# A change to a kernel

A Trainium2 kernel in Tile. Each change is traced through the code before it is run; then its result is given, and at the end why.

## The inputs

From the reference program:

~~~python
D_MODEL = 1024
BATCH = 1
SEQ = 1024
DEPTH = 2
GRID_W = 64
CTX_LEN = 256
EPS = 1e-6
POOL_WINDOWS = (2, 4, 8, 16)
POOL_GROUPS = len(POOL_WINDOWS)
POOL_GROUP_DIM = D_MODEL // 8
POOL_WIDTH = POOL_GROUPS * POOL_GROUP_DIM
SGU_HEADS = 4
SGU_HEAD_DIM = D_MODEL // 8
SGU_WIDTH = SGU_HEADS * SGU_HEAD_DIM
CHUNK = 128
AB_IN = 2 * POOL_WIDTH + 3 * SGU_WIDTH
AB_MIX = POOL_WIDTH + SGU_WIDTH
FNET_HEADS = 4
FNET_HEAD_DIM = D_MODEL // 8
FNET_WIDTH = FNET_HEADS * FNET_HEAD_DIM
MLA_HEADS = 8
QK_NOPE = 64
QK_ROPE = 32
V_DIM = 64
Q_LORA = D_MODEL // 4
KV_LORA = D_MODEL // 8
MLA_WIDTH = MLA_HEADS * V_DIM
CD_IN = 2 * FNET_WIDTH + Q_LORA + KV_LORA + QK_ROPE + MLA_WIDTH
CD_MIX = FNET_WIDTH + MLA_WIDTH
ROPE_AXIS = QK_ROPE // 2
ROPE_BASE = 10000.0
Q_BLOCK = 128
ALPHA = (2 * DEPTH) ** 0.25
BETA = (8 * DEPTH) ** -0.25
N_EVEN = (DEPTH + 1) // 2
N_ODD = DEPTH // 2
kernel_name = "hybrid_pool_sgu_fnet_mla_diffusion_block"
~~~

The reference program's inputs, by name, type and shape:

~~~text
x: float32 [1, 1024, 1024]
c: float32 [1, 1024]
ctx: float32 [1, 256, 1024]
c_ctx: float32 [1024]
ab_w_mod: float32 [1, 1024, 3072]
ab_b_mod: float32 [1, 3072]
ab_w_in: float32 [1, 1024, 2560]
ab_pool_w: float32 [1, 4, 128, 128]
ab_pool_scale: float32 [1, 512]
ab_sgu_w: float32 [1, 4, 128, 128]
ab_sgu_b: float32 [1, 4, 128]
ab_w_out: float32 [1, 1024, 1024]
ab_ln_g: float32 [1, 1024]
ab_ln_b: float32 [1, 1024]
cd_w_mod: float32 [1, 1024, 3072]
cd_b_mod: float32 [1, 3072]
cd_w_in: float32 [1, 1024, 1952]
cd_fnet_w: float32 [1, 512, 512]
cd_q_norm: float32 [1, 256]
cd_kv_norm: float32 [1, 128]
cd_w_q_up: float32 [1, 256, 768]
cd_w_kv_up: float32 [1, 128, 1024]
cd_w_out: float32 [1, 1024, 1024]
cd_ln_g: float32 [1, 1024]
cd_ln_b: float32 [1, 1024]
~~~

## The kernel

This version passes the check below. Parts that the changes do not touch are left out, as marked.

~~~python
import math
from contextlib import ExitStack
import numpy as np
import concourse.bass as bass
import concourse.tile as tile
from concourse import mybir
from concourse.masks import make_identity
F32 = mybir.dt.float32
F32R = mybir.dt.float32r
AF = mybir.ActivationFunctionType
ALU = mybir.AluOpType
AX = mybir.AxisListType
PSUM = bass.MemoryType.PSUM
DRAM = bass.MemoryType.DRAM
P = 128
D = 1024
S = 1024
C = 256
T = S + C
NT = T // P
NL = S // P
KT = D // P
EPS = 1e-6
ALPHA = 4 ** 0.25
WINDOWS = (2, 4, 8, 16)
HEADS = 8
ROPE = 32
NOPE = 64
VD = 64
DK = NOPE + ROPE
SCALE = DK ** -0.5
GRID_W = 64
R_C, R_CC, R_PS, R_G0, R_B0, R_BM0, R_BM1, R_QN, R_KN, R_ALL = 0, 8, 16, 20, 28, 36, 60, 84, 86, 87
def _f(ap):
    return ap.bitcast(F32)
def hybrid_block(tc, A):
    nc = tc.nc
    ctx = ExitStack()
    with ctx:
        _body(nc, tc, A, ctx)
def _body(nc, tc, A, ctx):
    def pool(name, bufs=1, side=None, space=None, stack=ctx):
        kw = {}
        if side:
            kw["side"] = side
        if space is not None:
            kw["space"] = space
        return stack.enter_context(tc.tile_pool(name=name, bufs=bufs, **kw))
    psums, st_ps = [], [ExitStack()]
    psums.append(pool("psum", space=PSUM, stack=st_ps[0]))
    def next_psum(name):
        st_ps[0].close()
        st_ps[0] = ctx.enter_context(ExitStack())
        psums.append(pool(name, space=PSUM, stack=st_ps[0]))
    con = pool("con")
    TR = (0, 5, 3, 5)
    def ps_mm(name, shape=(P, 512)):
        return psums[-1].tile(list(shape), F32, tag="mm", name=name, bufs=3)
    def ps_tr(name, shape=(P, 512)):
        return psums[-1].tile(list(shape), F32, tag="tr", name=name, bufs=TR[len(psums)])
    wp = pool("wp", bufs=2)
    keep = pool("keep")
    dram = pool("dram", space=DRAM)
    xn_d = dram.tile([S, D], F32, name="xn_d")
    ident = con.tile([P, P], F32, name="ident")
    make_identity(nc, ident)
    cols = con.tile([P, R_ALL], F32, name="cols")
    gate1_d = dram.tile([1, D], F32, name="gate1_d")
    def slot(pl, k, shape, dt, name):
        return pl.tile(shape, dt, tag=f"s{k}", name=name)
    def split(dH, dL, src, h="v", l="p"):
        if h == "v":
            nc.vector.tensor_copy(dH, src)
        else:
            nc.scalar.copy(dH, src)
        if l == "p":
            nc.gpsimd.tensor_sub(dL, src, _f(dH))
        else:
            nc.vector.tensor_sub(dL, src, _f(dH))
    class Weights:
        def __init__(self):
            self.order, self.state = [], {}
        def add(self, name, src, nk, n, dst=None, eng=None):
            self.order.append(name)
            self.state[name] = dict(src=src, nk=nk, n=n, dst=dst, eng=eng, todo=None)
        def fetch(self, name, lag=0.0, step=3.0, dst=None):
            w = self.state[name]
            if w["todo"] is not None:
                return
            nk, n = w["nk"], w["n"]
            if dst is None:
                h = wp.tile([P, 2048], F32R, tag="wH", name="wH_" + name)
                l = wp.tile([P, 2048], F32R, tag="wL", name="wL_" + name)
            else:
                h, l = dst
            h = h[:, :nk * n].rearrange("p (k n) -> p k n", k=nk)
            l = l[:, :nk * n].rearrange("p (k n) -> p k n", k=nk)
            w["hl"], w["todo"] = (h, l), []
            per = max(1, min(nk, 1024 // n))
            eng = w["eng"] or ("v", "p")
            for i, k0 in enumerate(range(0, nk, per)):
                kk = min(per, nk - k0)
                def step_fn(i=i, k0=k0, kk=kk):
                    split(h[:, k0:k0 + kk, :], l[:, k0:k0 + kk, :], w["raw"][i], eng[0], eng[1])
                def dma_fn(i=i, k0=k0, kk=kk):
                    raw = wp.tile([P, 1024], F32, tag="raw", name=f"raw_{name}_{k0}", bufs=3)
                    rv = raw[:, :kk * n].rearrange("p (k n) -> p k n", k=kk)
                    nc.sync.dma_start(out=rv, in_=w["src"][:, k0:k0 + kk, :])
                    w.setdefault("raw", {})[i] = rv
                w["todo"].append([dma_fn, step_fn, 0])
            for i, it in enumerate(w["todo"]):
                if i < 2:
                    self._go(it, 1)
                defer(lag + i * step, lambda it=it, i=i: (self._go(it, 2), i + 2 < len(w["todo"]) and
                                                         self._go(w["todo"][i + 2], 1)))
        @staticmethod
        def _go(it, upto):
            while it[2] < upto:
                it[it[2]]()
                it[2] += 1
        def use(self, name, ahead=True, lag=4.0, step=3.0):
            self.fetch(name)
            for it in self.state[name]["todo"]:
                self._go(it, 2)
            i = self.order.index(name)
            if ahead and i + 1 < len(self.order):
                self.fetch(self.order[i + 1], lag, step)
            return self.state[name]["hl"]
    W = Weights()
    def w_cols(w, c0, n):
        return w[:, c0:c0 + n].rearrange("(k p) n -> p k n", p=P)
    clock = [0.0]
    queue = []
    busy = [False]
    def defer(dt, fn):
        queue.append((clock[0] + dt, fn))
        queue.sort(key=lambda q: q[0])
    def tick(upto=None):
        if busy[0]:
            return
        busy[0] = True
        while queue and queue[0][0] <= (clock[0] if upto is None else upto):
            queue.pop(0)[1]()
        busy[0] = False
    def flush():
        tick(1e18)
    def spread(fns, dt, lag=0.0):
        for i, fn in enumerate(fns):
            defer(lag + i * dt, fn)
    def mm3(out, terms):
        width = 1
        for d_ in out.shape[1:]:
            width *= d_
        n = 3 * len(terms)
        i = 0
        for aH, aL, bH, bL in terms:
            for a, b in ((aH, bH), (aH, bL), (aL, bH)):
                nc.tensor.matmul(out, lhsT=a, rhs=b, start=(i == 0), stop=(i == n - 1))
                i += 1
            clock[0] += 3 * max(0.107, width * 0.000422)
            if i < n:
                tick()
    def rsqrt(sp, v, n, name, bias=EPS):
        s = sp.tile([P, n], F32, tag="rs_s", name="rs_s" + name, bufs=2)
        e = sp.tile([P, n], F32, tag="rs_e", name="rs_e" + name, bufs=2)
        r = sp.tile([P, n], F32, tag="rs_r", name="rs_r" + name, bufs=2)
        t = sp.tile([P, n], F32, tag="rs_t", name="rs_t" + name, bufs=2)
        nc.vector.tensor_scalar(e, v, 1.0, bias, op0=ALU.mult, op1=ALU.add)
        nc.scalar.activation(s, e, AF.Sqrt)
        nc.vector.reciprocal(r, s)
        nc.vector.tensor_mul(t, r, r)
        nc.vector.tensor_mul(t, t, e)
# ... lines 173 to 177 left out
    rows = ld.tile([R_ALL, P], F32, name="rows")
# ... lines 179 to 186 left out
    ones = hp.tile([P, P], F32, name="ones")
    nc.gpsimd.memset(ones, 1.0)
    tb = hp.tile([P, 8], F32, name="tb")
    scv = hp.tile([P, 2, KT], F32, name="scv")
    mod0 = hp.tile([P, 16, 2], F32, name="mod0")
    mod1 = hp.tile([P, 16, 2], F32, name="mod1")
# ... lines 193 to 207 left out
    mrow = ld.tile([2, 2048], F32, name="mrow")
# ... lines 209 to 216 left out
    def build_block(xs, sc_of, sh_of, hl, name):
        def step(kp):
            pt = ps_tr(f"pt{name}_{kp}", (P, 2, 256))
            for kk in range(2):
                for i in range(2):
                    k = 2 * kp + kk
                    nc.tensor.transpose(pt[:, kk, i * P:(i + 1) * P], xs[i][:, k * P:(k + 1) * P], ident)
            clock[0] += 0.44
            h32 = hp.tile([P, 2, 256], F32, tag="h32", name=f"h32{name}_{kp}", bufs=2)
            for kk in range(2):
                k = 2 * kp + kk
                nc.scalar.activation(h32[:, kk, :], pt[:, kk, :], AF.Identity, bias=sh_of(k), scale=sc_of(k))
            split(hl[:, 0, 2 * kp:2 * kp + 2, :], hl[:, 1, 2 * kp:2 * kp + 2, :], h32, "v", "p" if kp % 2 else "v")
# ... lines 230 to 241 left out
        hl = slot(keep if b in (0, 1) else var, b, [P, 2, KT, 256], F32R, f"h0_{b}")
        cnd = 0 if b < 4 else 1
        steps.append(build_block(xs, lambda k, cnd=cnd: mod0[:, 8 + k, cnd:cnd + 1],
                                 lambda k, cnd=cnd: mod0[:, k, cnd:cnd + 1], hl, f"a{b}"))
# ... lines 246 to 253 left out
    Y = [s_.rearrange("p (t k c) -> p t k c", t=4, k=KT) for s_ in S567]
    spare = S567[2][:, 2048:4096]
    gate0 = spare.rearrange("p (a d) -> p a d", a=2)
    def y_of(seg, k):
        return Y[seg][:, 0:(4 if seg < 2 else 2), k, :]
    SEG = ((0, 512), (512, 512), (1024, 256))
    def t_group(wh, wl, hs, evac, segs=(0, 1, 2)):
        for sg in segs:
            n = SEG[sg][1]
            for j in range(2):
                ps = ps_mm("ps_mm")
                for bb in range(n // 256):
                    h = hs[2 * sg + bb]
                    mm3(ps[:, bb * 256:(bb + 1) * 256],
                        [(wh[:, k, j * P:(j + 1) * P], wl[:, k, j * P:(j + 1) * P], h[:, 0, k, :], h[:, 1, k, :])
                         for k in range(KT)])
                evac(sg, j, ps[:, :n])
                tick()
# ... lines 272 to 276 left out
    def aux(src, nk, n, h, l, name):
        raw = wp.tile([P, 1024], F32, tag="raw", name="raw_" + name, bufs=3)
        rv = raw[:, :nk * n].rearrange("p (k n) -> p k n", k=nk)
        nc.sync.dma_start(out=rv, in_=src)
        split(h, l, raw[:, :nk * n], "v", "p")
    def weighted(w, c0, cnds, acc, name, done):
        def step(k):
            raw = wp.tile([P, 1024], F32, tag="raw", name=f"rawm{name}{k}", bufs=3)
            nc.sync.dma_start(out=raw, in_=w[k * P:(k + 1) * P, c0:c0 + 1024])
            def add():
                for i, cn in enumerate(cnds):
                    s = scv[:, cn, k:k + 1]
                    for q in range(2):
# ... lines 290 to 295 left out
                        else:
                            tmp = hp.tile([P, 512], F32, tag="h32", name="tmp", bufs=2)
# ... lines 298 to 303 left out
    def gate_rows(b, cnds, dst, name):
        def done(acc):
            out = dst
            if out is None:
                out = wp.tile([P, 1024], F32, tag="raw", name="gate1", bufs=3).rearrange("p (a d) -> p a d", a=1)
            br = wp.tile([P, D], F32, tag="raw", name="br" + name, bufs=3)
# ... lines 310 to 320 left out
    def mod_cols(q):
        def done(acc):
            ps = ps_tr("ps_t1", (P, 8, 2))
            def one(i, j):
                nc.tensor.matmul(ps[:, j, i:i + 1], lhsT=acc(i, slice(j * P, (j + 1) * P)), rhs=ones[:, 0:1],
                                 start=True, stop=True)
                clock[0] += 0.21
            spread([lambda i=i, j=j: one(i, j) for i in range(2) for j in range(8)] + [lambda: mod_add(q, ps)], 1.4)
        return done
    def mod_add(q, ps):
        m = mod1[:, q * 8:(q + 1) * 8, :]
        for c2 in range(2):
            nc.vector.tensor_add(m[:, :, c2], ps[:, :, c2], cols[:, R_BM1 + 8 * q:R_BM1 + 8 * q + 8])
        if q == 1:
            fold()
    def fold():
        nc.vector.tensor_scalar(mod1[:, 8:16, :], mod1[:, 8:16, :], 1.0, 1.0, op0=ALU.mult, op1=ALU.add)
        for c2 in range(2):
            nc.vector.tensor_mul(tb, mod1[:, 8:16, c2], cols[:, R_B0:R_B0 + 8])
            nc.vector.tensor_add(mod1[:, 0:8, c2], mod1[:, 0:8, c2], tb)
            nc.vector.tensor_mul(mod1[:, 8:16, c2], mod1[:, 8:16, c2], cols[:, R_G0:R_G0 + 8])
    def acc_in(slab):
        def acc(i, c):
            h, o = c.start // 512, c.start % 512
            a0 = (2 * i + h) * D + 512 + o
            return slab[:, a0:a0 + c.stop - c.start]
        return acc
# ... lines 348 to 353 left out
    pwH = pp.tile([P, 4 * P], F32R, name="pwH")
    pwL = pp.tile([P, 4 * P], F32R, name="pwL")
    ec = pp.tile([P, 4, 32], F32, name="ec")
    nc.gpsimd.dma_start(out=ec, in_=A["edge"].partition_broadcast(P))
    PADW = 8 + S + 8 + C + 8
    OFF = (8, 8 + 512, 8 + S + 8)
    half_done = set()
    def pool_sums(g, a):
        cur, m = a, 0
        for lv in range(g + 1):
            nx = pp.tile([P, PADW], F32, tag="S", name=f"S{g}{lv}", bufs=2)
# ... lines 365 to 370 left out
        for q, e0 in enumerate((8, S, 8 + S + 8, 8 + S + C)):
            nc.gpsimd.tensor_mul(cur[:, e0:e0 + 8], cur[:, e0:e0 + 8], ec[:, g, q * 8:(q + 1) * 8])
        return cur
    def pool_diff(g, a, cur, sg):
        n, o = SEG[sg][1], OFF[sg]
        d32 = spare[:, PADW:PADW + 512]
        dH = pp.tile([P, 512], F32R, tag="dH", name="dH")
        dL = pp.tile([P, 512], F32R, tag="dL", name="dL")
        nc.vector.scalar_tensor_tensor(d32[:, :n], cur[:, o:o + n], 1.0 / WINDOWS[g], a[:, o:o + n],
                                       op0=ALU.mult, op1=ALU.subtract)
        split(dH[:, :n], dL[:, :n], d32[:, :n], "s", "v")
        defer(4.0, lambda: pool_mix(g, sg, dH, dL))
    def pool_mix(g, sg, dH, dL):
        n = SEG[sg][1]
        ps = ps_tr("ps_p")
        mm3(ps[:, :n], [(pwH[:, g * P:(g + 1) * P], pwL[:, g * P:(g + 1) * P], dH[:, :n], dL[:, :n])])
        y, pv, sc = y_of(sg, g), ps[:, :n].rearrange("p (t c) -> p t c", c=P), cols[:, R_PS + g:R_PS + g + 1]
        if (sg, g) in half_done:
            nc.vector.scalar_tensor_tensor(y, pv, sc, y, op0=ALU.mult, op1=ALU.mult)
        else:
            nc.scalar.activation(y, pv, AF.Copy, scale=sc)
        half_done.add((sg, g))
    def pool_group(g, a, lag, step):
        cur = pool_sums(g, a)
        spread([lambda sg=sg: pool_diff(g, a, cur, sg) for sg in range(3)], step, lag)
    for ch in (1, 0):
# ... lines 397 to 399 left out
        pads = [pp.tile([P, PADW], F32, tag="pad", name=f"pad{ch}"), spare[:, 0:PADW]]
        for pd in pads:
            for a0 in (0, 8 + S, PADW - 8):
                nc.gpsimd.memset(pd[:, a0:a0 + 8], 0.0)
        def ev_a(sg, j, ps, pads=pads):
            nc.scalar.copy(pads[j][:, OFF[sg]:OFF[sg] + SEG[sg][1]], ps)
        t_group(wh, wl, h0, ev_a)
# ... lines 407 to 409 left out
        def ev_ga(sg, j, ps, ch=ch):
            g = 2 * ch + j
            y, pv, n = y_of(sg, g), ps.rearrange("p (t c) -> p t c", c=P), SEG[sg][1]
            if (sg, g) in half_done:
                sl = hp.tile([P, 512], F32, tag="h32", name="slg", bufs=2)[:, :n]
                nc.scalar.activation(sl, ps, AF.Silu)
                nc.vector.tensor_mul(y, sl.rearrange("p (t c) -> p t c", c=P), y)
            else:
                nc.scalar.activation(y, pv, AF.Silu)
            half_done.add((sg, g))
# ... lines 420 to 424 left out
    wsH = sv.tile([P, 4 * P], F32R, name="wsH")
    wsL = sv.tile([P, 4 * P], F32R, name="wsL")
    bsb = sv.tile([P, 4, P], F32, name="bsb")
    aux(A["ab_sgu_wT"], 4, P, wsH, wsL, "ws")
    nc.gpsimd.dma_start(out=bsb, in_=A["ab_sgu_b"].partition_broadcast(P))
    def v_norm(ch, t, vr):
        mv = sv.tile([P, 4, 2], F32, tag="mv", name="mv", bufs=2)
        for j in range(4):
            bs = sv.tile([P, 6], F32, tag="bs", name="bs", bufs=4)
# ... lines 434 to 436 left out
        vH = sv.tile([P, 512], F32R, tag="vH", name="vH", bufs=3)
        vL = sv.tile([P, 512], F32R, tag="vL", name="vL", bufs=3)
# ... lines 439 to 444 left out
    def v_gate(ch, t, vH, vL):
        pf = ps_tr("pf", (P, 2, P))
        for j in range(2):
            hd = 2 * ch + j
            mm3(pf[:, j, :], [(vH[:, j * P:(j + 1) * P], vL[:, j * P:(j + 1) * P],
                               wsH[:, hd * P:(hd + 1) * P], wsL[:, hd * P:(hd + 1) * P])])
        nc.vector.tensor_add(Y[t // 4][:, t % 4, 4 + 2 * ch:6 + 2 * ch, :], pf, bsb[:, 2 * ch:2 * ch + 2, :])
    for ch in range(2):
        wh, wl = W.use(f"v{ch}")
        for t in range(NT):
# ... lines 455 to 458 left out
            if t % 2 == 0:
                vr = hp.tile([P, 512], F32, tag="h32", name="vr", bufs=2)
# ... lines 461 to 464 left out
    for ch in range(2):
        wh, wl = W.use(f"u{ch}")
        def ev_u(sg, j, ps, ch=ch):
            y = y_of(sg, 4 + 2 * ch + j)
            nc.vector.tensor_mul(y, ps.rearrange("p (t c) -> p t c", c=P), y)
        t_group(wh, wl, h0, ev_u)
    for ch in range(2):
        wh, wl = W.use(f"gb{ch}")
        def ev_g(sg, j, ps, ch=ch):
            y = y_of(sg, 4 + 2 * ch + j)
            sl = hp.tile([P, 512], F32, tag="h32", name="sl", bufs=2)
            n = SEG[sg][1]
            nc.scalar.activation(sl[:, :n], ps, AF.Silu)
            nc.vector.tensor_mul(y, sl[:, :n].rearrange("p (t c) -> p t c", c=P), y)
# ... lines 479 to 503 left out
    def y_split(t):
        yhl = lp.tile([P, 2, KT, P], F32R, tag="yhl", name=f"yhl{t}", bufs=2)
        split(yhl[:, 0], yhl[:, 1], Y[t // 4][:, t % 4], "v", "p" if t else "v")
        return yhl
    def y_mm(ps, yhl, n):
        wh, wl = wo[n]
        mm3(ps[:, (n % 2) * 256:(n % 2 + 1) * 256],
            [(yhl[:, 0, k, :], yhl[:, 1, k, :], wh[:, k, :], wl[:, k, :]) for k in range(KT)])
    def residual(r, bs, ps, q, gate, res):
        c = slice(q * 512, (q + 1) * 512)
        nc.vector.tensor_mul(r[:, c], ps, gate[:, c])
        nc.vector.scalar_tensor_tensor(r[:, c], res[:, c], ALPHA, r[:, c], op0=ALU.mult, op1=ALU.add)
        nc.vector.bn_stats(bs[:, q, :], r[:, c])
    def row_norm(sp, r, bs, name):
        mv = sp.tile([P, 2], F32, tag="mv", name="mv" + name, bufs=2)
        nc.vector.bn_aggr(mv, bs.rearrange("p a b -> p (a b)"))
        rs = rsqrt(sp, mv[:, 1:2], 1, name)
        nb = sp.tile([P, 1], F32, tag="nb", name="nb" + name, bufs=2)
        nc.vector.tensor_scalar(nb, mv[:, 0:1], rs, -1.0, op0=ALU.mult, op1=ALU.mult)
        return rs, nb
# ... lines 524 to 526 left out
        nc.scalar.activation(r, r, AF.Identity, bias=nb, scale=rs)
# ... lines 528 to 540 left out
    for t in range(NT):
# ... lines 542 to 556 left out
        xt = wp.tile([P, D], F32, tag="raw", name=f"xr{t}", bufs=3)
        nc.sync.dma_start(out=xt, in_=src)
        r = S567[t // 4][:, (t % 4) * D:(t % 4 + 1) * D]
        bs = lp.tile([P, 2, 6], F32, tag="bs", name=f"bs{t}", bufs=2)
# ... lines 561 to 577 left out
    cH = slot(keep, 0, [P, 2 * S + T], F32R, "cH")
    keep2 = pool("keep2", stack=st_k)
    cL = keep2.tile([P, 2 * S + T], F32R, name="cL")
    krn = keep2.tile([P, NT, ROPE], F32, name="krn")
    st_lq, st4 = ExitStack(), ExitStack()
    lq = pool("lq", stack=st_lq)
    def c_post(t, ps, ss):
        lat = t < NL
        rs = rsqrt(lq, ss, 2, "q")
        z = lq.tile([P, 384], F32, tag="z", name="z", bufs=2)
        if lat:
            nc.vector.tensor_scalar(z[:, 0:256], ps[:, 0:256], rs[:, 0:1], None, op0=ALU.mult)
        nc.vector.tensor_scalar(z[:, 256:384], ps[:, 256:384], rs[:, 1:2], None, op0=ALU.mult)
        nc.vector.tensor_copy(krn[:, t, :], ps[:, 384:416])
        defer(2.0, lambda: c_turn(t, z))
    def c_turn(t, z):
        lat = t < NL
        js = range(0 if lat else 2, 3)
        pt = ps_tr("pt_c", (P, 3, P))
# ... lines 597 to 599 left out
        zt = lq.tile([P, 3, P], F32, tag="zt", name="zt", bufs=2)
# ... lines 601 to 608 left out
    for t in range(NT):
# ... lines 610 to 613 left out
        ps = ps_mm("ps_c")
        mm3(ps[:, c0:416], [(h[:, 0, k, o:o + P], h[:, 1, k, o:o + P], halves[k // 4][0][:, k % 4, c0:416],
                             halves[k // 4][1][:, k % 4, c0:416]) for k in range(KT)])
        ss = lq.tile([P, 2], F32, tag="ss", name="ss", bufs=2)
        sq = lq.tile([P, 256], F32, tag="sq", name="sq", bufs=1)
# ... lines 619 to 625 left out
    def rope_k():
        ktab = lq.tile([P, 2, NL, ROPE], F32, name="ktab")
        nc.gpsimd.dma_start(out=ktab, in_=A["ropeN"])
        t1 = lq.tile([P, NL, ROPE], F32, name="t1")
        t2 = lq.tile([P, NL, ROPE], F32, name="t2")
        nc.vector.tensor_mul(t1, krn[:, 0:NL, :], ktab[:, 0])
        for ax in range(2):
            for hf in range(2):
                d0, s0 = ax * 16 + hf * 8, ax * 16 + (1 - hf) * 8
                nc.vector.tensor_mul(t2[:, :, d0:d0 + 8], krn[:, 0:NL, s0:s0 + 8], ktab[:, 1, :, d0:d0 + 8])
        nc.vector.tensor_add(krn[:, 0:NL, :], t1, t2)
    defer(6.0, rope_k)
    acc1 = lq.tile([P, D], F32, name="acc1")
    spread(weighted(wm1, 2048, (0,), lambda i, c: acc1[:, c], "g1", gate_rows(A["cd_b_mod"], (0,), None, "g1")), 3.8, 1.0)
    X = slot(var, 7, [P, NL, 512], F32, "X")
# ... lines 641 to 656 left out
    def fold_x(hd, dst):
        c = slice(hd * P, (hd + 1) * P)
        xm = fp.tile([P, 1024], F32, tag="xm", name="xm")
        xpp = fp.tile([P, 4, P], F32, tag="xpp", name="xpp")
        m3 = xm.rearrange("p (t c) -> p t c", c=P)
        nc.gpsimd.tensor_sub(m3[:, 0:4], X[:, 0:4, c], X[:, 4:8, c])
        nc.gpsimd.tensor_add(xpp, X[:, 0:4, c], X[:, 4:8, c])
        nc.gpsimd.tensor_add(m3[:, 4:6], xpp[:, 0:2], xpp[:, 2:4])
        nc.gpsimd.tensor_sub(m3[:, 6:8], xpp[:, 0:2], xpp[:, 2:4])
        split(dst[:, 0], dst[:, 1], xm, "s", "p")
        xh_of[hd] = dst
    defer(8.0, lambda: fold_x(0, fp.tile([P, 2, 1024], F32R, name="xh0")))
    for dst, nm in ((fg, "fg"), (dg, "dg")):
        for ch in range(2):
            wh, wl = W.use(f"{nm}{ch}")
            def ev_s(sg, j, ps, dst=dst, ch=ch):
                nc.scalar.activation(dst[:, 2 * ch + j, sg * 512:(sg + 1) * 512], ps, AF.Silu)
            t_group(wh, wl, h1, ev_s, (0, 1))
    flush()
    k1H, k1L = W.use("k1", lag=0.0, step=0.0)
    k2H, k2L = W.use("k2", ahead=False)
    YT = [slot(var, 2 + pr, [P, 2, 2, S], F32R, f"YT{pr}") for pr in range(2)]
    xs4 = slot(var, 4, [P, 2, 2, 1024], F32R, "xs4")
    uv = slot(var, 5, [P, 2, 2, 1024], F32R, "uv")
    def stage1(hd):
        xh = xh_of[hd]
        def xt_(hl, i):
            return xh[:, hl, i * P:(i + 1) * P]
        po = ps_mm("po")
        mm3(po, [(xt_(0, i), xt_(1, i), k1H[:, i, :], k1L[:, i, :]) for i in range(4)])
        pe = ps_mm("pe")
        mm3(pe[:, 0:256], [(xt_(0, 4 + i), xt_(1, 4 + i), k2H[:, i, :], k2L[:, i, :]) for i in range(2)])
        mm3(pe[:, 256:512], [(xt_(0, 6 + i), xt_(1, 6 + i), k2H[:, 2 + i, :], k2L[:, 2 + i, :]) for i in range(2)])
        uvh = uv[:, hd % 2]
        po3 = po.rearrange("p (v n) -> p v n", v=2)
# ... lines 692 to 695 left out
        u5 = fp.tile([P, 2], F32, tag="u5", name="u5", bufs=2)
        for e in range(2):
            nc.vector.tensor_copy(u5[:, e:e + 1], pe[:, 128:129])
        nc.scalar.copy(odd[0], po3)
        nc.vector.tensor_sub(odd[1], po3, _f(odd[0]))
        nc.scalar.copy(even[0], pe4)
        for v in range(2):
            nc.vector.tensor_sub(even[1][:, v], pe4[:, v], _f(even[0][:, v]))
        for i in range(2):
            nc.vector.tensor_scalar(uvh[:, i, 768:769], u5[:, 0:1], 0.0, 0.0, op0=ALU.mult, op1=ALU.mult)
        u5r = fp.tile([P, 2, 2], F32R, tag="u5r", name="u5r", bufs=2)
        split(u5r[:, 0, :], u5r[:, 1, :], u5, "v", "v")
        return uvh, u5r
    def stage2(hd, uvh, u5r):
        cs = lambda hl, v: (k2H, k2L)[hl][:, 4, v * P:(v + 1) * P]
        pP = ps_tr("pP")
        pQ = ps_tr("pQ")
        p5 = ps_tr("p5", (P, 2))
        mm3(pQ, [(cs(0, 1), cs(1, 1), uvh[:, 0, 512:1024], uvh[:, 1, 512:1024])])
        mm3(pP, [(cs(0, 0), cs(1, 0), uvh[:, 0, 0:512], uvh[:, 1, 0:512])])
        mm3(p5, [(cs(0, 0), cs(1, 0), u5r[:, 0, :], u5r[:, 1, :])])
        qs = fp.tile([P, 512], F32, tag="xpp", name="qs")
        nc.scalar.copy(qs, pQ)
        y = fp.tile([P, S], F32, tag="xm", name="y")
        nc.vector.tensor_sub(y[:, 1:512:2], pP[:, 0:256], qs[:, 0:256])
        nc.vector.tensor_add(y[:, 1023:512:-2], pP[:, 0:256], qs[:, 0:256])
        nc.vector.tensor_sub(y[:, 0:512:4], pP[:, 256:384], qs[:, 256:384])
        nc.vector.tensor_add(y[:, 1020:512:-4], pP[:, 257:384], qs[:, 257:384])
        nc.vector.tensor_sub(y[:, 2:512:4], pP[:, 384:512], qs[:, 384:512])
        nc.vector.tensor_add(y[:, 1022:512:-4], pP[:, 384:512], qs[:, 384:512])
        nc.vector.tensor_copy(y[:, 512:513], p5[:, 0:1])
        yt = YT[hd // 2]
        split(yt[:, hd % 2, 0], yt[:, hd % 2, 1], y, "s", "p")
    fold_x(1, xs4[:, 1])
    mid = {}
    for hd in range(5):
# ... lines 732 to 738 left out
    for ot in range(4):
        for q in range(2):
            ps = ps_mm("ps_y")
            s = slice(q * 512, (q + 1) * 512)
            mm3(ps, [(fwH[:, i, ot * P:(ot + 1) * P], fwL[:, i, ot * P:(ot + 1) * P],
                      YT[i // 2][:, i % 2, 0, s], YT[i // 2][:, i % 2, 1, s]) for i in range(4)])
            nc.vector.tensor_mul(fg[:, ot, s], ps, fg[:, ot, s])
# ... lines 746 to 750 left out
    st5 = ExitStack()
    ap_ = pool("ap", side="right", stack=st5)
    wqH, wqL = W.use("wq", lag=0.0, step=0.0)
    wkH, wkL = W.use("wk", ahead=False)
    kT = [ap_.tile([DK, 2, T], F32R, name=f"kT{i}") for i in range(2)]
    tab = ap_.tile([P, S], F32, name="tab")
    nc.gpsimd.dma_start(out=tab[NOPE:DK], in_=A["ropeT"][:, 0, :])
    nc.gpsimd.dma_start(out=tab[DK:P], in_=A["ropeT"][:, 1, :])
    krp = [ap_.tile([P, 256], F32, tag=f"{nm}", name="krp", bufs=1) for nm in ("o", "qsw")]
    ckH = cH[:, 2 * S:2 * S + T]
    ckL = cL[:, 2 * S:2 * S + T]
    for i in range(2):
        nc.vector.memset(krp[i][:, 0:DK], 0.0)
    for t in range(NT):
        nc.vector.tensor_copy(krp[t % 2][:, NOPE:DK], krn[:, t, :])
        pt = ps_tr("pt_k")
        nc.tensor.transpose(pt[:DK, :P], krp[t % 2][:, 0:DK], ident)
        s = slice(t * P, (t + 1) * P)
        for i in range(2):
            nc.scalar.copy(kT[i][NOPE:DK, 0, s], pt[NOPE:DK, :P])
        nc.vector.tensor_sub(kT[0][NOPE:DK, 1, s], pt[NOPE:DK, :P], _f(kT[0][NOPE:DK, 0, s]))
        nc.vector.tensor_sub(kT[1][NOPE:DK, 1, s], pt[NOPE:DK, :P], _f(kT[1][NOPE:DK, 0, s]))
    qT_of, V_of, P_of, mx_of = {}, {}, {}, {}
    def k_piece(hd, sg):
        a0, n = SEG[sg]
        pk = ps_tr("pk")
        cw = slice(hd * NOPE, (hd + 1) * NOPE)
        mm3(pk[0:NOPE, :n], [(wkH[:, 0, cw], wkL[:, 0, cw], ckH[:, a0:a0 + n], ckL[:, a0:a0 + n])])
        kt = kT[hd % 2]
        nc.scalar.copy(kt[0:NOPE, 0, a0:a0 + n], pk[0:NOPE, :n])
        nc.vector.tensor_sub(kt[0:NOPE, 1, a0:a0 + n], pk[0:NOPE, :n], _f(kt[0:NOPE, 0, a0:a0 + n]))
    def q_piece(hd, qq):
        if hd not in qT_of:
            qT_of[hd] = ap_.tile([DK, 2, S], F32R, tag="qT", name=f"qT{hd}", bufs=2)
        qT = qT_of[hd]
        s = slice(qq * 256, (qq + 1) * 256)
        pq = ps_tr("pq")[:, 0:256]
        cw = slice(hd * P, (hd + 1) * P)
        mm3(pq, [(wqH[:, k, cw], wqL[:, k, cw], cH[:, k * S + qq * 256:k * S + qq * 256 + 256],
                  cL[:, k * S + qq * 256:k * S + qq * 256 + 256]) for k in range(2)])
        q32 = ap_.tile([P, 256], F32, tag="q32", name="q32", bufs=1)
        qs = ap_.tile([P, 256], F32, tag="qsw", name="qsw", bufs=1)
        nc.scalar.activation(q32, pq, AF.Copy, scale=SCALE)
        nc.vector.tensor_mul(qs[NOPE:DK], q32[DK:P], tab[DK:P, s])
        nc.gpsimd.tensor_mul(q32[NOPE:DK], q32[NOPE:DK], tab[NOPE:DK, s])
        nc.gpsimd.tensor_add(q32[NOPE:DK], q32[NOPE:DK], qs[NOPE:DK])
        split(qT[:, 0, s], qT[:, 1, s], q32[0:DK], "s", "p")
    def v_piece(pr, t):
        if pr not in V_of:
            V_of[pr] = ap_.tile([P, NT, 2, 2, VD], F32R, tag="V", name=f"V{pr}", bufs=2)
        V = V_of[pr]
        pv = ps_tr("pv")[:, 0:P]
        ts_ = slice(t * P, (t + 1) * P)
        cw = slice(512 + pr * P, 512 + (pr + 1) * P)
        mm3(pv, [(ckH[:, ts_], ckL[:, ts_], wkH[:, 0, cw], wkL[:, 0, cw])])
        pv3 = pv.rearrange("p (h d) -> p h d", d=VD)
        nc.scalar.copy(V[:, t, :, 0, :], pv3)
        nc.vector.tensor_sub(V[:, t, :, 1, :], pv3, _f(V[:, t, :, 0, :]))
    def s_piece(i, j):
        hd, qt = i // NL, i % NL
        qT, kt = qT_of[hd], kT[hd % 2]
        k0, n = SEG[j]
        qs_ = slice(qt * P, (qt + 1) * P)
        if j == 0:
            mx_of[i] = ap_.tile([P, 10], F32, tag="mx", name="mx", bufs=4), []
        mx, sc = mx_of[i]
        if j < 2:
            sc.append(psums[-1].tile([P, 512 + 512 * j], F32, tag=f"s{j}", name=f"s{j}", bufs=2 - j))
        ps = sc[0][:, :] if j == 0 else sc[1][:, (j - 1) * 512:(j - 1) * 512 + n]
        mm3(ps, [(qT[:, 0, qs_], qT[:, 1, qs_], kt[:, 0, k0:k0 + n], kt[:, 1, k0:k0 + n])])
        if j == 0:
            nc.vector.tensor_reduce(out=mx[:, 0:1], in_=ps, axis=AX.X, op=ALU.max)
        if j < 2:
            return
        nc.vector.tensor_reduce(out=mx[:, 1:2], in_=sc[1][:, 0:768], axis=AX.X, op=ALU.max)
        nc.vector.tensor_reduce(out=mx[:, 3:4], in_=mx[:, 0:2], axis=AX.X, op=ALU.max, negate=True)
        p32 = ap_.tile([P, T], F32, tag="p32", name=f"p32_{i}", bufs=5)
        for e, (e0, en) in ((1, (512, 768)), (0, (0, 512))):
            nc.scalar.activation(p32[:, e0:e0 + en], sc[e][:, :en], AF.Exp, bias=mx[:, 3:4], scale=1.0,
                                 accum_out=mx[:, 4 + e:5 + e])
        nc.vector.tensor_reduce(out=mx[:, 7:8], in_=mx[:, 4:6], axis=AX.X, op=ALU.add)
        nc.vector.reciprocal(mx[:, 8:9], mx[:, 7:8])
        nc.gpsimd.tensor_scalar(p32, p32, mx[:, 8:9], 1.0, op0=ALU.mult, op1=ALU.mult)
        P_of[i] = p32
    pT_of, av_of = {}, {}
    def t_piece(B, kp):
        pt = ps_tr("pt_p")
        for kk in range(2):
            for i in range(2):
                k = 2 * kp + kk
                nc.tensor.transpose(pt[:, kk * 256 + i * P:kk * 256 + (i + 1) * P],
                                    P_of[2 * B + i][:, k * P:(k + 1) * P], ident)
        pT = ap_.tile([P, 2, 512], F32R, tag="pT", name="pT", bufs=3)
        nc.scalar.copy(pT[:, 0, :], pt)
        nc.vector.tensor_sub(pT[:, 1, :], pt, _f(pT[:, 0, :]))
        pT_of[B, kp] = pT
    def a_piece(B, kp):
        hd, qb = B // 4, B % 4
        if kp == 0:
            av_of[B] = psums[-1].tile([P, 256], F32, tag="av", name="av", bufs=1)
        av = av_of[B]
        pT = pT_of.pop((B, kp))
        for kk in range(2):
            k = 2 * kp + kk
            vv = V_of[hd // 2][:, k, hd % 2].rearrange("p a d -> p (a d)")
            for hl in (1, 0):
                nc.tensor.matmul(av, lhsT=vv, rhs=pT[:, hl, kk * 256:(kk + 1) * 256],
                                 start=(k == 0 and hl == 1), stop=(k == NT - 1 and hl == 0))
        if kp < NT // 2 - 1:
            return
        o = ap_.tile([P, 256], F32, tag="o", name="o", bufs=1)
        lo, hi = (slice(0, 64), slice(64, 128)) if hd % 2 == 0 else (slice(64, 128), slice(0, 64))
        nc.scalar.copy(o[lo], av[hi])
        nc.vector.tensor_add(o[lo], av[lo], o[lo])
        dv = dg[lo, hd // 2, qb * 256:(qb + 1) * 256]
        nc.gpsimd.tensor_mul(dv, dv, o[lo])
    NB = HEADS * 4
    LEAD = 4
    LAG = 2
    ORDER = "TSXATSXATSSXATSXATSXA"
    for sg in range(3):
        k_piece(0, sg)
    for qq in range(4):
        q_piece(0, qq)
    for i in range(LEAD):
        for j in range(3):
            s_piece(i, j)
        for t in range(i * 3, min(NT, i * 3 + 3)):
            v_piece(0, t)
    behind = []
    for B in range(NB):
        hd, qb = B // 4, B % 4
        extra = {}
        if hd + 1 < HEADS:
            n_ = hd + 1
            if qb == 0:
                extra = {0: (k_piece, n_, 0), 1: (k_piece, n_, 1), 2: (k_piece, n_, 2), 3: (q_piece, n_, 0),
                         4: (q_piece, n_, 1)}
            elif qb == 1:
                extra = {0: (q_piece, n_, 2), 2: (q_piece, n_, 3)}
            elif hd < HEADS - 2:
                v0 = 5 * (hd % 2) + 2 * (qb - 2)
                extra = {1: (v_piece, hd // 2 + 1, v0), 3: (v_piece, hd // 2 + 1, v0 + 1)}
                if qb == 3:
                    extra[4] = (v_piece, hd // 2 + 1, v0 + 2)
        nxt = [(i, j) for i in (2 * B + LEAD, 2 * B + LEAD + 1) if i < HEADS * NL for j in range(3)]
        kp, xp_ = 0, 0
        for tok in ORDER:
            if tok == "T":
                t_piece(B, kp)
                behind.append((B, kp))
                kp += 1
            elif tok == "S" and nxt:
                s_piece(*nxt.pop(0))
            elif tok == "X":
                if xp_ in extra:
                    fn, a1, a2 = extra[xp_]
                    fn(a1, a2)
                xp_ += 1
            elif tok == "A" and len(behind) > LAG:
                a_piece(*behind.pop(0))
        if hd == HEADS - 1 and qb == 0:
            W.fetch("z0", 2.0, 0.0)
            W.fetch("z1", 2.0, 0.0)
        clock[0] += 8.0
        tick()
    for bk in behind:
        a_piece(*bk)
    flush()
    st5.close()
    st_k.close()
    next_psum("psum_b")
    st6 = ExitStack()
    fin = pool("fin", stack=st6)
    wo = [W.use("z0", ahead=False), W.use("z1", ahead=False)]
    for n in (2, 3):
        hl = fin.tile([P, 2, 2048], F32R, name=f"wz{n}")
        W.state[f"z{n}"]["eng"] = (("v", "p"), ("s", "v"))[n - 2]
        W.fetch(f"z{n}", 0.0, 0.0, dst=(hl[:, 0, :], hl[:, 1, :]))
        wo.append(W.use(f"z{n}", ahead=False))
    gate1 = fin.tile([P, D], F32, name="gate1")
    nc.gpsimd.dma_start(out=gate1, in_=gate1_d.partition_broadcast(P))
    vec = {}
    for nm in ("ab_ln_g", "ab_ln_b", "cd_ln_g", "cd_ln_b"):
        vec[nm] = fin.tile([P, D], F32, name="v_" + nm)
        nc.gpsimd.dma_start(out=vec[nm], in_=A[nm].partition_broadcast(P))
    def z_ready(t):
        s = slice(t * P, (t + 1) * P)
        yhl = fin.tile([P, 2, KT, P], F32R, tag="yhl", name=f"yz{t}", bufs=2)
        for i, src in enumerate((fg, dg)):
            k = slice(4 * i, 4 * i + 4)
            split(yhl[:, 0, k], yhl[:, 1, k], src[:, :, s], "v", "p" if i else "v")
        xt = fin.tile([P, D], F32, tag="xt", name=f"xf{t}", bufs=2)
        nc.sync.dma_start(out=xt, in_=xn_d[s, :])
        nc.gpsimd.tensor_mul(xt, xt, vec["ab_ln_g"])
        nc.gpsimd.tensor_add(xt, xt, vec["ab_ln_b"])
        return yhl, xt
    ready = [z_ready(0), z_ready(1)]
    for t in range(NL):
        yhl, xt = ready[t]
        r = fin.tile([P, D], F32, tag="r", name=f"rz{t}", bufs=2)
        bs = fin.tile([P, 2, 6], F32, tag="bs", name=f"bz{t}", bufs=2)
        for q in range(2):
# ... lines 954 to 956 left out
            residual(r, bs, ps, q, gate1, xt)
        if t + 2 < NL:
            ready.append(z_ready(t + 2))
        rs, nb = row_norm(fin, r, bs, f"z{t}")
        for q in range(2):
            c = slice(q * 512, (q + 1) * 512)
            nc.scalar.activation(r[:, c], r[:, c], AF.Identity, bias=nb, scale=rs)
            nc.vector.tensor_mul(r[:, c], r[:, c], vec["cd_ln_g"][:, c])
            nc.vector.tensor_add(r[:, c], r[:, c], vec["cd_ln_b"][:, c])
# ... lines 966 to 968 left out
def _tables():
    edge = np.ones((4, 32), np.float32)
    for g, w in enumerate(WINDOWS):
        for si, L in enumerate((S, C)):
            t = np.arange(L)
            cnt = np.clip(t + w - w // 2, 0, L) - np.clip(t - w // 2, 0, L)
# ... lines 975 to 982 left out
    m = np.arange(128)[None, :]
    a0 = 2 * np.pi * ((n * 4 * m) % 1024) / 1024
    s0 = np.sin(a0)
    s0[:, 0] = np.cos(np.pi * np.arange(256))
    a2 = 2 * np.pi * ((n * (4 * m + 2)) % 1024) / 1024
    i = np.arange(128)
    ac = 2 * np.pi * ((i[:, None] * i[None, :]) % 128) / 128
    nrm = 1.0 / math.sqrt(1024 * 128)
    dft2 = np.concatenate([
        np.concatenate([np.cos(a0), s0], 1),
        np.concatenate([np.cos(a2), np.sin(a2)], 1),
        np.concatenate([np.cos(ac) * nrm, np.sin(ac) * nrm], 1)], 0)
    rowp = (np.arange(S) // GRID_W).astype(np.float32)
    colp = (np.arange(S) % GRID_W).astype(np.float32)
    inv = (np.float32(10000.0) ** (-np.arange(0, 16, 2, dtype=np.float32) / np.float32(16))).astype(np.float32)
    cos = np.zeros((S, ROPE), np.float32)
    sin = np.zeros((S, ROPE), np.float32)
    for ax, pos in enumerate((rowp, colp)):
        ang = (pos[:, None] * inv).astype(np.float32)
        for hf in range(2):
            o = ax * 16 + hf * 8
            cos[:, o:o + 8] = np.cos(ang)
            sin[:, o:o + 8] = np.sin(ang) * (-1.0 if hf == 0 else 1.0)
    ropeT = np.stack([cos.T, sin.T], 1)
    ropeN = np.stack([cos.reshape(NL, P, ROPE), sin.reshape(NL, P, ROPE)], 0).transpose(2, 0, 1, 3)
    return {"edge": edge, "dft1": dft1.astype(np.float32), "dft2": dft2.astype(np.float32),
            "ropeT": ropeT, "ropeN": np.ascontiguousarray(ropeN)}
def _layout(inputs):
# ... lines 1011 to 1021 left out
    a["ab_sgu_b"] = g["ab_sgu_b"][0]
    wq = g["cd_w_q_up"][0].reshape(256, HEADS, DK)
    rope = wq[:, :, NOPE:]
    swap = rope.reshape(256, HEADS, 2, 2, 8)[:, :, :, ::-1, :].reshape(256, HEADS, ROPE)
    a["cd_w_q"] = np.concatenate([wq, swap], 2).reshape(256, HEADS * P)
    wkv = g["cd_w_kv_up"][0].reshape(P, HEADS, NOPE + VD)
    a["cd_w_kv"] = np.concatenate([wkv[:, :, :NOPE].reshape(P, -1), wkv[:, :, NOPE:].reshape(P, -1)], 1)
    a.update(_tables())
    return {k: np.ascontiguousarray(v) for k, v in a.items()}
def kernel(**inputs):
    import concourse.bacc as bacc
    from concourse.bass_utils import run_bass_kernel_spmd
    arrays = _layout(inputs)
    nc = bacc.Bacc("TRN2", target_bir_lowering=False, num_devices=1)
    A = {k: nc.dram_tensor(f"in_{k}", v.shape, F32, kind="ExternalInput").ap() for k, v in arrays.items()}
    A["out"] = nc.dram_tensor("out_x", (S, D), F32, kind="ExternalOutput").ap()
    with tile.TileContext(nc) as tc:
        hybrid_block(tc, A)
    r = run_bass_kernel_spmd(nc, [{f"in_{k}": v for k, v in arrays.items()}], core_ids=[0])
    return r.results[0]["out_x"].reshape(1, S, D)
~~~

## The check

Each version is built for the chip and then run in the instruction-level simulator with its race detector on. The run must end, and the outputs must be finite and agree with the reference within bounds. A version can fail by a data race, a semaphore race, a deadlock, NaN or inf, wrong values, a read of memory that it has not written, or a refusal by the build. The simulator fills memory that was never written with NaN and refuses most reads of bytes that still belong to an earlier tile. Tile gives a tile its slot at its first write; tiles of one tag take their slots in the order in which the code first writes them, while other ready work may be reordered; a deadlock over slots is found when the kernel is built. The race detector takes semaphore waits and drains, with what follows from them, as order. Queue order serves between TensorE's matmuls and transposes, except in the row-tile case below; on another engine it does not order a compute instruction's write after an earlier compute instruction's read, whatever the distance. It also counts as data races, when nothing orders them, two engines on one PSUM bank and 32-partition quadrant, reads included; two matmuls from different row tiles of one tiling mode into one bank and quadrant; and two Pool instructions in which different Q7 cores both read or both write the same 16 partitions, the cores being counted from each operand's start partition. A wait on an engine's compute instruction covers its earlier compute instructions. Most reads of SBUF or PSUM bytes last written under another tensor's name are refused, padding included.

## Change 1, to the kernel above

~~~diff
--- before.py
+++ after.py
@@ -54,6 +54,7 @@
         psums.append(pool(name, space=PSUM, stack=st_ps[0]))
     con = pool("con")
     TR = (0, 5, 3, 5)
+    PATTERN = ("SEMHSRxSLdMMyTAHTEzLXAxHTEyLXoz", "SEMHSRxSLdMMyATHAEzLTHAELXo")
     def ps_mm(name, shape=(P, 512)):
         return psums[-1].tile(list(shape), F32, tag="mm", name=name, bufs=3)
     def ps_tr(name, shape=(P, 512)):
@@ -770,15 +771,30 @@
             nc.scalar.copy(kT[i][NOPE:DK, 0, s], pt[NOPE:DK, :P])
         nc.vector.tensor_sub(kT[0][NOPE:DK, 1, s], pt[NOPE:DK, :P], _f(kT[0][NOPE:DK, 0, s]))
         nc.vector.tensor_sub(kT[1][NOPE:DK, 1, s], pt[NOPE:DK, :P], _f(kT[1][NOPE:DK, 0, s]))
-    qT_of, V_of, P_of, mx_of = {}, {}, {}, {}
+    qT_of, V_of, P_of, mx_of, pT_of = {}, {}, {}, {}, {}
+    todo = {c: [] for c in "SMERGTHLAodXxyz"}
+    def put(c, *fns):
+        todo[c[0]].append((c, fns))
+    def run(tokens):
+        for t in tokens:
+            if todo[t]:
+                c, fns = todo[t].pop(0)
+                fns[0]()
+                if len(fns) > 1:
+                    put(c[1:], *fns[1:])
+    def pin(ins):
+        return tc.keep_in_program_order(ins)
+    def mm3p(out, aH, aL, bH, bL):
+        for i, (a, b) in enumerate(((aH, bH), (aH, bL), (aL, bH))):
+            pin(nc.tensor.matmul(out, lhsT=a, rhs=b, start=(i == 0), stop=(i == 2)))
     def k_piece(hd, sg):
         a0, n = SEG[sg]
         pk = ps_tr("pk")
         cw = slice(hd * NOPE, (hd + 1) * NOPE)
-        mm3(pk[0:NOPE, :n], [(wkH[:, 0, cw], wkL[:, 0, cw], ckH[:, a0:a0 + n], ckL[:, a0:a0 + n])])
+        mm3p(pk[0:NOPE, :n], wkH[:, 0, cw], wkL[:, 0, cw], ckH[:, a0:a0 + n], ckL[:, a0:a0 + n])
         kt = kT[hd % 2]
-        nc.scalar.copy(kt[0:NOPE, 0, a0:a0 + n], pk[0:NOPE, :n])
-        nc.vector.tensor_sub(kt[0:NOPE, 1, a0:a0 + n], pk[0:NOPE, :n], _f(kt[0:NOPE, 0, a0:a0 + n]))
+        put("xy", lambda: pin(nc.scalar.copy(kt[0:NOPE, 0, a0:a0 + n], pk[0:NOPE, :n])),
+            lambda: pin(nc.vector.tensor_sub(kt[0:NOPE, 1, a0:a0 + n], pk[0:NOPE, :n], _f(kt[0:NOPE, 0, a0:a0 + n]))))
     def q_piece(hd, qq):
         if hd not in qT_of:
             qT_of[hd] = ap_.tile([DK, 2, S], F32R, tag="qT", name=f"qT{hd}", bufs=2)
@@ -786,15 +802,27 @@
         s = slice(qq * 256, (qq + 1) * 256)
         pq = ps_tr("pq")[:, 0:256]
         cw = slice(hd * P, (hd + 1) * P)
-        mm3(pq, [(wqH[:, k, cw], wqL[:, k, cw], cH[:, k * S + qq * 256:k * S + qq * 256 + 256],
-                  cL[:, k * S + qq * 256:k * S + qq * 256 + 256]) for k in range(2)])
-        q32 = ap_.tile([P, 256], F32, tag="q32", name="q32", bufs=1)
-        qs = ap_.tile([P, 256], F32, tag="qsw", name="qsw", bufs=1)
-        nc.scalar.activation(q32, pq, AF.Copy, scale=SCALE)
-        nc.vector.tensor_mul(qs[NOPE:DK], q32[DK:P], tab[DK:P, s])
-        nc.gpsimd.tensor_mul(q32[NOPE:DK], q32[NOPE:DK], tab[NOPE:DK, s])
-        nc.gpsimd.tensor_add(q32[NOPE:DK], q32[NOPE:DK], qs[NOPE:DK])
-        split(qT[:, 0, s], qT[:, 1, s], q32[0:DK], "s", "p")
+        n = 0
+        for k in range(2):
+            x = slice(k * S + qq * 256, k * S + qq * 256 + 256)
+            for a, b in ((wqH, cH), (wqH, cL), (wqL, cH)):
+                pin(nc.tensor.matmul(pq, lhsT=a[:, k, cw], rhs=b[:, x], start=(n == 0), stop=(n == 5)))
+                n += 1
+        t32 = []
+        def take():
+            t32.append(ap_.tile([P, 256], F32, tag="q32", name="q32", bufs=1))
+            pin(nc.scalar.activation(t32[0], pq, AF.Copy, scale=SCALE))
+        def turn():
+            q32 = t32[0]
+            qs = ap_.tile([P, 256], F32, tag="qsw", name="qsw", bufs=1)
+            pin(nc.vector.tensor_mul(qs[NOPE:DK], q32[DK:P], tab[DK:P, s]))
+            pin(nc.gpsimd.tensor_mul(q32[NOPE:DK], q32[NOPE:DK], tab[NOPE:DK, s]))
+            pin(nc.gpsimd.tensor_add(q32[NOPE:DK], q32[NOPE:DK], qs[NOPE:DK]))
+        def parts():
+            q32 = t32[0]
+            pin(nc.scalar.copy(qT[:, 0, s], q32[0:DK]))
+            pin(nc.gpsimd.tensor_sub(qT[:, 1, s], q32[0:DK], _f(qT[:, 0, s])))
+        put("xyz", take, turn, parts)
     def v_piece(pr, t):
         if pr not in V_of:
             V_of[pr] = ap_.tile([P, NT, 2, 2, VD], F32R, tag="V", name=f"V{pr}", bufs=2)
@@ -802,10 +830,10 @@
         pv = ps_tr("pv")[:, 0:P]
         ts_ = slice(t * P, (t + 1) * P)
         cw = slice(512 + pr * P, 512 + (pr + 1) * P)
-        mm3(pv, [(ckH[:, ts_], ckL[:, ts_], wkH[:, 0, cw], wkL[:, 0, cw])])
+        mm3p(pv, ckH[:, ts_], ckL[:, ts_], wkH[:, 0, cw], wkL[:, 0, cw])
         pv3 = pv.rearrange("p (h d) -> p h d", d=VD)
-        nc.scalar.copy(V[:, t, :, 0, :], pv3)
-        nc.vector.tensor_sub(V[:, t, :, 1, :], pv3, _f(V[:, t, :, 0, :]))
+        put("xy", lambda: pin(nc.scalar.copy(V[:, t, :, 0, :], pv3)),
+            lambda: pin(nc.vector.tensor_sub(V[:, t, :, 1, :], pv3, _f(V[:, t, :, 0, :]))))
     def s_piece(i, j):
         hd, qt = i // NL, i % NL
         qT, kt = qT_of[hd], kT[hd % 2]
@@ -814,36 +842,39 @@
         if j == 0:
             mx_of[i] = ap_.tile([P, 10], F32, tag="mx", name="mx", bufs=4), []
         mx, sc = mx_of[i]
+        ps = psums[-1].tile([P, n], F32, tag="mm", name=f"s{j}", bufs=4)
+        sc.append(ps)
+        mm3p(ps, qT[:, 0, qs_], qT[:, 1, qs_], kt[:, 0, k0:k0 + n], kt[:, 1, k0:k0 + n])
+        def top():
+            pin(nc.vector.tensor_reduce(out=mx[:, j:j + 1], in_=ps, axis=AX.X, op=ALU.max))
+            if j == 2:
+                pin(nc.vector.tensor_reduce(out=mx[:, 3:4], in_=mx[:, 0:3], axis=AX.X, op=ALU.max, negate=True))
         if j < 2:
-            sc.append(psums[-1].tile([P, 512 + 512 * j], F32, tag=f"s{j}", name=f"s{j}", bufs=2 - j))
-        ps = sc[0][:, :] if j == 0 else sc[1][:, (j - 1) * 512:(j - 1) * 512 + n]
-        mm3(ps, [(qT[:, 0, qs_], qT[:, 1, qs_], kt[:, 0, k0:k0 + n], kt[:, 1, k0:k0 + n])])
-        if j == 0:
-            nc.vector.tensor_reduce(out=mx[:, 0:1], in_=ps, axis=AX.X, op=ALU.max)
-        if j < 2:
+            put("M", top)
             return
-        nc.vector.tensor_reduce(out=mx[:, 1:2], in_=sc[1][:, 0:768], axis=AX.X, op=ALU.max)
-        nc.vector.tensor_reduce(out=mx[:, 3:4], in_=mx[:, 0:2], axis=AX.X, op=ALU.max, negate=True)
         p32 = ap_.tile([P, T], F32, tag="p32", name=f"p32_{i}", bufs=5)
-        for e, (e0, en) in ((1, (512, 768)), (0, (0, 512))):
-            nc.scalar.activation(p32[:, e0:e0 + en], sc[e][:, :en], AF.Exp, bias=mx[:, 3:4], scale=1.0,
-                                 accum_out=mx[:, 4 + e:5 + e])
-        nc.vector.tensor_reduce(out=mx[:, 7:8], in_=mx[:, 4:6], axis=AX.X, op=ALU.add)
-        nc.vector.reciprocal(mx[:, 8:9], mx[:, 7:8])
-        nc.gpsimd.tensor_scalar(p32, p32, mx[:, 8:9], 1.0, op0=ALU.mult, op1=ALU.mult)
         P_of[i] = p32
-    pT_of, av_of = {}, {}
+        def raise_(e):
+            e0, en = SEG[e]
+            pin(nc.scalar.activation(p32[:, e0:e0 + en], sc[e], AF.Exp, bias=mx[:, 3:4], scale=1.0,
+                                     accum_out=mx[:, 4 + e:5 + e]))
+        def inv():
+            pin(nc.vector.tensor_reduce(out=mx[:, 7:8], in_=mx[:, 4:7], axis=AX.X, op=ALU.add))
+            pin(nc.vector.reciprocal(mx[:, 8:9], mx[:, 7:8]))
+            pin(nc.gpsimd.tensor_scalar(p32, p32, mx[:, 8:9], 1.0, op0=ALU.mult, op1=ALU.mult))
+        put("MEEER", top, lambda: raise_(0), lambda: raise_(1), lambda: raise_(2), inv)
     def t_piece(B, kp):
         pt = ps_tr("pt_p")
         for kk in range(2):
             for i in range(2):
                 k = 2 * kp + kk
-                nc.tensor.transpose(pt[:, kk * 256 + i * P:kk * 256 + (i + 1) * P],
-                                    P_of[2 * B + i][:, k * P:(k + 1) * P], ident)
+                pin(nc.tensor.transpose(pt[:, kk * 256 + i * P:kk * 256 + (i + 1) * P],
+                                        P_of[2 * B + i][:, k * P:(k + 1) * P], ident))
         pT = ap_.tile([P, 2, 512], F32R, tag="pT", name="pT", bufs=3)
-        nc.scalar.copy(pT[:, 0, :], pt)
-        nc.vector.tensor_sub(pT[:, 1, :], pt, _f(pT[:, 0, :]))
         pT_of[B, kp] = pT
+        put("HL", lambda: pin(nc.scalar.copy(pT[:, 0, :], pt)),
+            lambda: pin(nc.vector.tensor_sub(pT[:, 1, :], pt, _f(pT[:, 0, :]))))
+    av_of = {}
     def a_piece(B, kp):
         hd, qb = B // 4, B % 4
         if kp == 0:
@@ -853,69 +884,71 @@
         for kk in range(2):
             k = 2 * kp + kk
             vv = V_of[hd // 2][:, k, hd % 2].rearrange("p a d -> p (a d)")
-            for hl in (1, 0):
-                nc.tensor.matmul(av, lhsT=vv, rhs=pT[:, hl, kk * 256:(kk + 1) * 256],
-                                 start=(k == 0 and hl == 1), stop=(k == NT - 1 and hl == 0))
+            for hl in (0, 1):
+                pin(nc.tensor.matmul(av, lhsT=vv, rhs=pT[:, hl, kk * 256:(kk + 1) * 256],
+                                     start=(k == 0 and hl == 0), stop=(k == NT - 1 and hl == 1)))
         if kp < NT // 2 - 1:
             return
         o = ap_.tile([P, 256], F32, tag="o", name="o", bufs=1)
         lo, hi = (slice(0, 64), slice(64, 128)) if hd % 2 == 0 else (slice(64, 128), slice(0, 64))
-        nc.scalar.copy(o[lo], av[hi])
-        nc.vector.tensor_add(o[lo], av[lo], o[lo])
         dv = dg[lo, hd // 2, qb * 256:(qb + 1) * 256]
-        nc.gpsimd.tensor_mul(dv, dv, o[lo])
+        def join():
+            pin(nc.vector.tensor_add(o[lo], av[lo], o[lo]))
+            pin(nc.gpsimd.tensor_mul(dv, dv, o[lo]))
+        put("od", lambda: pin(nc.scalar.copy(o[lo], av[hi])), join)
     NB = HEADS * 4
     LEAD = 4
-    LAG = 2
-    ORDER = "TSXATSXATSSXATSXATSXA"
-    for sg in range(3):
-        k_piece(0, sg)
-    for qq in range(4):
-        q_piece(0, qq)
+    side = []
+    for n_ in range(1, HEADS):
+        for sg in range(3):
+            side.append((4 * n_ - 2, 4 * n_ - 6, k_piece, n_, sg))
+        for qq in range(4):
+            side.append((4 * n_ - 2 + qq, 4 * n_ - 6 + qq, q_piece, n_, qq))
+    for pr in range(1, HEADS // 2):
+        for t in range(NT):
+            side.append((8 * pr, 8 * pr - 8, v_piece, pr, t))
+    side.sort(key=lambda x: x[0])
+    def aside(B):
+        for x in side:
+            if x[1] <= B:
+                side.remove(x)
+                put("X", lambda: x[2](x[3], x[4]))
+                return
+    early = [(k_piece, 0, sg) for sg in range(3)] + [(q_piece, 0, qq) for qq in range(4)]
+    for fn, a1, a2 in early:
+        fn(a1, a2)
+        run("xyz")
+    vs = [(v_piece, 0, t) for t in range(NT)]
     for i in range(LEAD):
         for j in range(3):
-            s_piece(i, j)
-        for t in range(i * 3, min(NT, i * 3 + 3)):
-            v_piece(0, t)
-    behind = []
+            put("S", lambda i=i, j=j: s_piece(i, j))
+        run("SMSMSMEEER")
+        for _ in range(3):
+            if vs:
+                fn, a1, a2 = vs.pop(0)
+                fn(a1, a2)
+                run("xy")
+        run("z")
     for B in range(NB):
-        hd, qb = B // 4, B % 4
-        extra = {}
-        if hd + 1 < HEADS:
-            n_ = hd + 1
-            if qb == 0:
-                extra = {0: (k_piece, n_, 0), 1: (k_piece, n_, 1), 2: (k_piece, n_, 2), 3: (q_piece, n_, 0),
-                         4: (q_piece, n_, 1)}
-            elif qb == 1:
-                extra = {0: (q_piece, n_, 2), 2: (q_piece, n_, 3)}
-            elif hd < HEADS - 2:
-                v0 = 5 * (hd % 2) + 2 * (qb - 2)
-                extra = {1: (v_piece, hd // 2 + 1, v0), 3: (v_piece, hd // 2 + 1, v0 + 1)}
-                if qb == 3:
-                    extra[4] = (v_piece, hd // 2 + 1, v0 + 2)
-        nxt = [(i, j) for i in (2 * B + LEAD, 2 * B + LEAD + 1) if i < HEADS * NL for j in range(3)]
-        kp, xp_ = 0, 0
-        for tok in ORDER:
-            if tok == "T":
-                t_piece(B, kp)
-                behind.append((B, kp))
-                kp += 1
-            elif tok == "S" and nxt:
-                s_piece(*nxt.pop(0))
-            elif tok == "X":
-                if xp_ in extra:
-                    fn, a1, a2 = extra[xp_]
-                    fn(a1, a2)
-                xp_ += 1
-            elif tok == "A" and len(behind) > LAG:
-                a_piece(*behind.pop(0))
-        if hd == HEADS - 1 and qb == 0:
+        for half in range(2):
+            i = 2 * B + LEAD + half
+            if i < HEADS * NL:
+                for j in range(3):
+                    put("S", lambda i=i, j=j: s_piece(i, j))
+            if half == 0:
+                for kp in range(NT // 2):
+                    put("T", lambda kp=kp: t_piece(B, kp))
+                    put("A", lambda B=B, kp=kp: a_piece(B, kp))
+            for _ in range(PATTERN[half].count("X")):
+                aside(B)
+            run(PATTERN[half])
+        if B == NB - 4:
             W.fetch("z0", 2.0, 0.0)
             W.fetch("z1", 2.0, 0.0)
         clock[0] += 8.0
         tick()
-    for bk in behind:
-        a_piece(*bk)
+    while any(todo.values()):
+        run("EMRTHLAodXxyz")
     flush()
     st5.close()
     st_k.close()
~~~

### Trace

1. The hunks, in the diff's order.
- `PATTERN`: two token strings, one per half of a block.
- `todo`, `put`, `run`, `pin`, `mm3p`: a deferred queue per letter; `run` pops at most one entry per token and re-queues the rest of a chain.
- `k_piece`, `q_piece`, `v_piece`: matmuls at once into tag `tr`; copies and subtractions deferred as "xy" or "xyz"; tags `q32`, `qsw`.
- `s_piece`: three `mm` PSUM tiles with bufs=4 replace `s0`/`s1`; chains "M" and "MEEER"; `mx` columns 0 to 8.
- `t_piece`: transposes at once; the two writes of `pT` deferred as "HL".
- `a_piece`: the `hl` order becomes (0, 1); its tail becomes "od".
- Main loop: `side`/`aside` feed "X"; "T" and "A" entries are put in half 0; a draining loop ends it.

2. Do the closures bind the right values? `aside` makes a fresh `x` on each call and returns straight after `put`, so the pair kept is the one removed. The "S" lambdas bind `i` and `j`. The "T" lambda binds only `kp` and takes `B` late. That is harmful only if a "T" entry outlives its block. "T" occurs three times in `PATTERN[0]` and twice in `PATTERN[1]`: 5 = NT // 2. Every entry is popped in its own block, so the late `B` is harmless.

3. PSUM space. The former tags were `s0` (2 banks), `s1` (one two-bank tile), `av` (1) and `tr`. If this section uses the second pool, `TR` gives 3 and the sum was 8. Now `mm` takes 4, `av` 1 and `tr` 3: again 8. The place where that pool opens is left out, so the index is taken from the three nonzero `TR` entries.

4. Scores. In the prologue each `i` runs "SMSMSMEEER". Three `mm` tiles are written, maxima go to `mx[:, 0:1]`, `1:2`, `2:3`, then `3:4` reads `0:3`, all written. The exps write sums to columns 4, 5 and 6, and `inv` reads `4:7`. All are written in program order before their reads.
For block 0, half 0, i=4: S makes score 0; the M after the first S reduces it; S, S make scores 1 and 2; "MM" reduces both; two later E tokens do exps 0 and 1. Exp 2 falls on the first E of half 1, just after S of i=5 has taken the fourth `mm` slot. Four slots suffice.

5. `p32` with 5 slots. Tiles 0 to 4 fill them. `p32_5` is first written by the E after the second A of half 1, while `p32_0` is last read by transpose kp=4, the second T of that half, which comes later in the text. Could that lock up? The exp waits on TensorE. Transpose kp=4 needs `p32_0`, `p32_1` and a `tr` slot. The `tr` order is T0, T1, X0, T2, X1, T3, T4, so T4 reuses T2's slot, whose H and L come at the fourth token and at the L before "d" of half 1, both ahead of that exp. TensorE can therefore reach T4 without the exp, if `pin` keeps order per engine; the body of `tc.keep_in_program_order` is not shown. No cycle appears from the printed lines.

6. Side work. Head 1's k pieces and its first q piece are first needed by S of i=8, in block 2 half 0. Blocks 0 and 1 offer three X each, six in all, and the sort puts deadline 2 (three k, one q) first. `kT[0]` is rewritten for head 2 from block 2, after i=7 was scored in block 1. Over eight steady blocks 24 X tokens meet 14 k/q and 10 v pieces. It fits exactly.

7. Now the new order of the value product. `t_piece` ends with `pT_of[B, kp] = pT` and `put("HL", ...)`: the tile is registered, but neither half is written. Its writers are `nc.scalar.copy(pT[:, 0, :], pt)` under H and `nc.vector.tensor_sub(pT[:, 1, :], ...)` under L. In half 0, `put("T", ...)` and `put("A", ...)` enqueue all five of each before `run(PATTERN[half])`.
Does something hold A back? The old guard `len(behind) > LAG` is removed, and `run` tests only `if todo[t]`.

8. Block 0, half 0 by hand, "SEMHSRxSLdMMy" then "TAHTEzLXAxHTEyLXoz". Queue H is empty at the first H token, and L is empty at the first L. T runs `t_piece(0, 0)`: four transposes into `pt`, and H queued. The next token is A. Queue "A" holds five entries, so `a_piece(0, 0)` runs now. `pT_of.pop((0, 0))` succeeds, and the matmul takes `rhs=pT[:, 0, 0:256]`, then `pT[:, 1, 0:256]`. No instruction has written any byte of that tile; H comes one token later and L four tokens after that.

9. Can dependency tracking repair it? It orders a read after writes already issued. Here the writes are issued after the read, so they become later writers that must follow it. The bytes read have no producer, and on this first trip no earlier `pT` tile exists.

10. The other trips. kp=1: "...HTEzLXAxH" puts A before its H, again unwritten. kp=2: T near the end of half 0, H and L early in half 1, then A: written. kp=3: "ATHA" leaves H done and L pending, so the low half is unwritten. kp=4: "LTHAEL" likewise. The A tokens, two plus three, equal five per block, so no lag ever builds up, and every block repeats the pattern.

11. The tail. `av` has one buffer, and "o" and "d" follow the fifth A: `o` at the end of half 1, `d` in the next half 0 before its first A. `join` is queued behind the copy in its chain, so `o[lo]` is written before it is read. Copying `av[hi]` into `o[lo]` is the old access unchanged.

12. Weighing. Slots, PSUM banks, closures and side work hold up. The fault of steps 7 to 10 is certain on every schedule: the first value matmul reads a `pT` that nobody has written. Since a tile gets its slot at its first write, the builder might instead balk at the read or find a cycle, but in kind it is a read of unwritten memory. The forecast is that this version fails on that read, ahead of any NaN or wrong value that would come from it.

Verdict before the run: it reads memory that it has not written, or goes out of bounds (chance of passing: 4 in 100).

### Result

The version read memory that it had not written, or went out of bounds.

~~~text
RuntimeError: Attempt to read data for sbuf tensor pT_8219 (id: 647) accessed memory that's potentially conflicting with
  - YT1_7455 (line 71, 
~~~

## Trying a fix

Steps 7 to 10 found it: pT_8219 (id 647) is read unwritten, over bytes still held by YT1_7455; the message is cut after line 71. The A queue needs two empty turns first, restoring LAG = 2 while respecting three pT slots and the single av.

~~~diff
--- before.py
+++ after.py
@@ -930,4 +930,6 @@
                 run("xy")
         run("z")
+    for _ in range(2):
+        put("A", lambda: None)
     for B in range(NB):
         for half in range(2):
~~~

Half 0 now runs pieces 3 and 4 of the previous block, half 1 runs 0, 1 and 2, each after its H and L. Three pT slots suffice, and "o" and "d" precede the next av. The drain takes the last two pieces. The remaining risk is the exp that waits for transpose kp=4 later in the text, or a race hidden so far, but the traced orders close, so a pass is likely. Chance of passing: 85 in 100.

The patched version passed the check.

The run confirms that the two empty turns order every read of `pT` after its writes; the patched version was not run on a chip. The patch cures the fault. It runs each value product two A tokens later, which is the lag that the kernel before the change kept. "Needs" is too strong for the read alone: queuing each A behind its L would also order it. With these tokens, though, that would run kp=0 at the second A of half 0, before "o" and "d" of the previous block are issued, so the single `av` would ask for those tokens to move too. The order still rests on token counts without a guard, and the T lambda's late `B` deserves binding too.

## Why change 1 failed

The deciding rule is the checker's: most reads of bytes still held under another tile's name are refused, this one among them; and dependency tracking orders a read only after writes already issued. In the passing kernel `t_piece` issued both writes of `pT` itself, before `a_piece` could run. A chip would be harmed too (not run): by the code, the product would take stale bytes as probabilities, and the Trainium skill's overview states that engines synchronise only through semaphores.

The trace in hindsight. The forecast was right. Step 8 decided it with the token walk "T, A, H", and the counts of step 10 hold on a recount.

The result settles step 12's doubt whether "the builder might instead balk at the read or find a cycle": the refusal came at a read. Step 3's pool index and step 5's order under `pin` rested on lines not shown; the patched version's pass met no space refusal or deadlock there.

To carry over. When producers and consumers are split into separately popped queues driven by a token string, walk the tokens from the first trip until the state of the queues repeats, and check that each consumer is popped only after its writers have been issued. A tile entered in a dictionary is not yet a tile written.
